# A change to a kernel

A Trainium2 kernel in raw Bass. Each change is traced through the code before it is run; then its result is given, and at the end why.

## The inputs

From the reference program:

~~~python
D_MODEL = 1024
BATCH = 1
SEQ = 512
DEPTH = 2
DEC_BATCH = 8
DEC_SEQ = 16
PAST_LEN = 256
CHUNK = 64
N_HEADS = 8
HEAD_DIM = 64
ATT_W = N_HEADS * HEAD_DIM
IDX_HEADS = 4
IDX_DIM = 64
TOPK_MAX = 256
CONV_W = 512
CONV_K = 3
D_FF = 2816
Q_BLOCK = 64
ROPE_THETA = 10000.0
EPS = 1e-6
NEG = -1e30
IDX_SCALE = (IDX_DIM ** -0.5) * (IDX_HEADS ** -0.5)
IN_SIZES = (ATT_W, ATT_W, ATT_W, IDX_HEADS * IDX_DIM, IDX_DIM, IDX_HEADS, CONV_W, CONV_W, CONV_W, 2 * D_MODEL)
W_IN_COLS = sum(IN_SIZES)
kernel_name = 'dsa_shortconv_macaron_stream_step'
_drawn_inputs = setup_inputs
def setup_inputs(seed: int = 0) -> dict:
    key = jax.random.key(seed)
    ks = jax.random.split(key, 20)
    f = jnp.float32
    def w(k, shape, fan_in):
        return jax.random.normal(k, shape, f) * (fan_in ** -0.5)
    def gain(k, shape):
        return 1.0 + 0.01 * jax.random.normal(k, shape, f)
    return {
        'x_prompt': jax.random.normal(ks[0], (BATCH, SEQ, D_MODEL), f),
        'x_sample': jax.random.normal(ks[1], (DEC_BATCH, DEC_SEQ, D_MODEL), f),
        'cache_k': jax.random.normal(ks[2], (DEPTH, DEC_BATCH, PAST_LEN, N_HEADS, HEAD_DIM), f),
        'cache_v': jax.random.normal(ks[3], (DEPTH, DEC_BATCH, PAST_LEN, N_HEADS, HEAD_DIM), f),
        'cache_kidx': jax.random.normal(ks[4], (DEPTH, DEC_BATCH, PAST_LEN, IDX_DIM), f),
        'state_conv': jax.random.normal(ks[5], (DEPTH, DEC_BATCH, CONV_K - 1, CONV_W), f),
        'ffn1_norm': gain(ks[6], (DEPTH, D_MODEL)),
        'ffn1_up': w(ks[7], (DEPTH, D_MODEL, 2 * D_FF), D_MODEL),
        'ffn1_down': w(ks[8], (DEPTH, D_FF, D_MODEL), D_FF),
        'mix_norm': gain(ks[9], (DEPTH, D_MODEL)),
        'w_in': w(ks[10], (DEPTH, D_MODEL, W_IN_COLS), D_MODEL),
        'conv_w': w(ks[11], (DEPTH, CONV_K, CONV_W), CONV_K),
        'w_branch': w(ks[12], (DEPTH, ATT_W + CONV_W, D_MODEL), ATT_W),
        'w_out': w(ks[13], (DEPTH, D_MODEL, D_MODEL), D_MODEL),
        'ffn2_norm': gain(ks[14], (DEPTH, D_MODEL)),
        'ffn2_up': w(ks[15], (DEPTH, D_MODEL, 2 * D_FF), D_MODEL),
        'ffn2_down': w(ks[16], (DEPTH, D_FF, D_MODEL), D_FF),
        'final_norm': gain(ks[17], (D_MODEL,)),
    }
def setup_inputs(seed=0):
    import zlib
    import numpy as np
    out = dict(_drawn_inputs(seed))
    spreads = {}
    factors = {'ffn1_norm': 4.025,
     'ffn2_norm': 51.784,
     'final_norm': 188.797,
     'mix_norm': 3.648,
     'cache_k': 3.185,
     'cache_v': 4.357}
    for name, (base, spread) in spreads.items():
        noise = np.random.default_rng([zlib.crc32(name.encode()), seed]).standard_normal(out[name].shape)
        drawn = base * np.exp(spread * noise) if base else spread * noise
        out[name] = __import__('jax').numpy.asarray(drawn.astype(out[name].dtype))
    for name, factor in factors.items():
        out[name] = (out[name] * factor).astype(out[name].dtype)
    return out
~~~

## The kernel

This version passes the check below. Parts that the changes do not touch are left out, as marked.

~~~python
from contextlib import ExitStack
import numpy as np
import concourse.bass as bass
from concourse import mybir
D_MODEL, SEQ, DEPTH, STREAMS, NEW, PAST = 1024, 512, 2, 8, 16, 256
HEADS, HD, ATT_W = 8, 64, 512
IDX_HEADS, CONV_W, D_FF = 4, 512, 2816
EPS = 1e-6
TOP_PROMPT = min(256, SEQ // 4)
TOP_STREAM = min(256, (PAST + NEW) // 4)
P = 128
T = SEQ + STREAMS * NEW
KEYS = PAST + NEW
HALF = T // 2
KB = D_MODEL // P
# ... lines 16 to 18 left out
AB = ATT_W // P
CB = CONV_W // P
PLAIN = 3
# ... lines 22 to 27 left out
FFN_TILES = 2 * PLAIN + KB * len(GROUPS)
Q_AT, V_AT = 3, 3 + 2 * AB + 1
PROJ = V_AT + KB // 2 + 3 * CB
PROJ_RES = 3 + 2 * AB + 1 + 3 * CB
MIX_TILES = PROJ + 3 * KB + KB
FFN1_AT, MIX_AT, FFN2_AT = 0, FFN_TILES, FFN_TILES + MIX_TILES
GATE_AT = MIX_AT + PROJ
# ... lines 35 to 37 left out
MIX_RES, GATE_RES = FFN_TILES, FFN_TILES + PROJ_RES
OUT_RES, FFN2_RES = GATE_RES + 2 * KB, GATE_RES + 3 * KB
RESULTS = FFN2_RES + FFN_TILES
# ... lines 41 to 45 left out
IDX_COLS = {1: 2 * P, 2: 3 * P, 3: 4 * P, 4: PAST + P}
# ... lines 47 to 49 left out
ATT_UNITS, ITEMS = [], []
# ... lines 51 to 56 left out
NU, NI, PAIRS = len(ATT_UNITS), len(ITEMS), HEADS // 2
ITEM_OF = [i for i, units in enumerate(ITEMS) for _ in units]
PROMPT_BEFORE = [sum(k == "prompt" for k, _, _ in ATT_UNITS[:u]) for u in range(NU)]
CONV_AT, CONV_RES = GATE_AT - 3 * CB, GATE_RES - 3 * CB
# ... lines 61 to 68 stand in the diff
LATE_CONV = 3 * CB - EARLY_CONV
ACT_SQUARES = 5
# ... lines 71 to 80 stand in the diff
B16 = mybir.dt.bfloat16
ALU = mybir.AluOpType
ACT = mybir.ActivationFunctionType
AX = mybir.AxisListType.X
def build(nc, wts, x_in, gains_in, cos_in, sin_in, ident_in, bmask_in, convw_in, state_in,
          kcache_in, vcache_in, kidx_in, y_out, k_out, v_out, ki_out, conv_out):
    ctx = ExitStack()
    with ctx:
# ... lines 89 to 97 left out
        h_hi, _ = new("h_hi", [P, KB, T], R)
        h_lo, _ = new("h_lo", [P, KB, T], R)
# ... lines 100 to 102 left out
        w_hi, w_hi_at = new("w_hi", [P, 2, KB * P], R)
# ... lines 104 to 125 left out
        sin_t, sin_at = new("sin_t", [P, T])
# ... lines 127 to 191 left out
        zero = total[:, 3:4]
        waited, _ = new("waited", [P, 6])
        warm = waited[:, 4:5]
# ... lines 195 to 215 left out
            def count(self, L, k):
                return L * self.per_layer + (k + self.ahead)
# ... lines 218 to 224 left out
        evacuated = Signal("evacuated", RESULTS, 2)
# ... lines 226 to 271 left out
        sin_done = Signal("sin_done", 11)
        roped = Signal("roped", 11)
# ... lines 274 to 303 left out
        kq_hi = Signal("kq_hi", PAIRS)
# ... lines 305 to 320 left out
        stored = Signal("stored", 16 * 3)
# ... lines 322 to 342 left out
        def _(sp):
# ... lines 344 to 356 left out
            def pair_free(L, q):
                sp.wait_ge(strip_ready["S3"].sem, strip_ready["S3"].count(L, q + 1))
                sp.wait_ge(sums_done["S4"].sem, sums_done["S4"].count(L, q + 1))
                sp.wait_ge(strip_ready["A22"].sem, strip_ready["A22"].count(L, q + 1))
            def load_pair(L, q, i, weight):
                if i >= 2:
                    pair_free(L, q - 2)
                sem, _ = pairs_landed(L, q)
# ... lines 365 to 370 stand in the diff
                n, w, q = n0 + 2 * PLAIN, w0 + 2 * PLAIN, f * NP
                for g, pairs in enumerate(SEGMENTS):
# ... lines 373 to 379 stand in the diff
                        if j < 2:
                            load(L, n + j, w + j, after_odd=q + (pairs - 1) // 2 * 2 - 1)
# ... lines 382 to 403 left out
        def _(pool):
            def low(L, k, i=0, half=None, tokens=None, alone=False):
                cols = slice(0, KB * P) if half is None else slice(half * KB * P // 2, (half + 1) * KB * P // 2)
                pool.wait_ge(hi_ready.sem, hi_ready.count(L, k + 1) + 2 * i)
                if tokens:
                    pool.wait_ge(h_ready.sem, h_ready.count(L, tokens - KB))
                s = k % 2
                ins = nc.gpsimd.tensor_tensor(w_lo[:, s, cols], w_raw[:, s, cols], w_hi[:, s, cols].bitcast(F),
                                              ALU.subtract)
                if half != 0 or alone:
                    ins.then_inc(lo_ready.sem, 1)
# ... lines 415 to 432 left out
            def convolve(L, ct, part_=None):
                u0, u1, y = tmp[:, 1, :], tap1[:, :], tmp[:, 2, :]
                u0s, u1s, ys = [z[:, SEQ:T].rearrange("p (b t) -> p b t", t=NEW) for z in (u0, u1, y)]
                pool.wait_ge(conv_scaled.sem, conv_scaled.count(L, ct + 1))
                steps = [(y[:, 1:SEQ], u1[:, 0:SEQ - 1], 0), (ys[:, :, 1:NEW], u1s[:, :, 0:NEW - 1], 0),
                         (y[:, 2:SEQ], u0[:, 0:SEQ - 2], 1), (ys[:, :, 2:NEW], u0s[:, :, 0:NEW - 2], 2),
                         (ys[:, :, 0:2], past[:, ct, :, :], 4)]
                for out, src, after in {None: steps, 0: steps[:2], 1: steps[2:]}[part_]:
                    if after:
                        pool.wait_ge(conv_step.sem, conv_step.count(L, 5 * ct + after))
                    if after == 4:
                        pool.wait_ge(conv_past.sem, conv_past.count(L, 4 * ct + 4))
                    nc.gpsimd.tensor_tensor(out, out, src, ALU.add).then_inc(conv_step.sem, 1)
# ... lines 446 to 472 left out
            for L in range(DEPTH):
# ... lines 474 to 485 left out
                low(L, CONV_AT + 3)
                convolve(L, 0)
                low(L, CONV_AT + 4)
                gate_conv(L, 0)
# ... lines 490 to 517 stand in the diff
                with pool.Fori(0, (FFN2_AT - GATE_AT - 4) // 2) as i:
                    for k in range(2):
                        low(L, GATE_AT + 4 + k, i)
                ffn(L, 1, FFN2_AT)
        @block.tensor
        def _(pe):
# ... lines 524 to 530 left out
            def linear(L, n, m, s, hi, lo, blocks=KB, before_last=None, out=None, after_block=None, frees_rows=False):
                out = res(s) if out is None else out
                pe.wait_ge(evacuated.sem, evacuated.count(L, m - 1))
# ... lines 534 to 593 left out
            def opening_pair():
                def half_products(s, w, a, c, first=False, last=False):
                    for half in range(2):
                        ins = nc.tensor.matmul(lin[s][:, half, 0:HALF], w[:, s, c * P:(c + 1) * P],
# ... lines 598 to 620 stand in the diff
                    rows = slice(32 * g, 32 * g + 32)
                    ins = nc.tensor.matmul(bank[:, g, 0:PART], pick[rows, 0:1].to_broadcast([32, P]),
                                           root_inv[rows, :], start=True, stop=True)
                ins.then_inc(spread_done.sem, 1)
# ... lines 625 to 730 left out
            def idx_unit(L, u):
# ... lines 732 to 740 left out
                else:
                    pe.wait_ge(qi_placed.sem, qi_placed.count(L, h + 1))
                    for pair in range(4):
                        cols = slice(32 * pair, 32 * pair + 32)
# ... lines 745 to 749 left out
            def logits(L, u):
                kind, a, h = ATT_UNITS[u]
                if kind == "stream":
# ... lines 753 to 759 left out
                    for c in range(AB):
                        cols = slice(32 * c, 32 * c + 32)
# ... lines 762 to 764 left out
                else:
                    n, pair = unit_columns(u), h // 2
# ... lines 767 to 791 left out
            def weigh(L, item):
# ... lines 793 to 807 left out
                else:
                    pair = h // 2
# ... lines 810 to 827 left out
            for L in range(DEPTH):
# ... lines 829 to 875 left out
                pe.wait_ge(evacuated.sem, evacuated.count(L, m - 1))
# ... lines 877 to 883 left out
                for step in range(NU + 3):
                    if step == 3:
                        pe.wait_ge(evacuated.sem, evacuated.count(L, m))
                    if step < NU and step in (ITEMS[ITEM_OF[step]][0],):
                        logits(L, step)
                    if 0 <= step - 5 < NU and ATT_UNITS[step - 5][0] == "stream":
                        turn_rows(L, step - 5)
# ... lines 891 to 897 stand in the diff
                            ins.then_inc(tile_done.sem, 1)
                    new_tile = bool(PIECES[step]) and PIECES[step][0][1] == 0
                    for tile, c in PIECES[step] if not new_tile else []:
                        piece(tile, c)
                    if 0 <= step - 2 < NU:
# ... lines 903 to 907 left out
                with pe.Fori(0, KB // 2) as jj:
                    pe.wait_ge(evacuated.sem, evacuated.count(L, GATE_RES))
                    for j2 in range(2):
                        for s in range(2):
                            if s:
                                pe.wait_ge(o_kept.sem, o_kept.count(L, NI))
                            pe.wait_ge(evacuated.sem, evacuated.count(L, GATE_RES - 1 + 2 * j2 + s + 4 * jj))
# ... lines 915 to 940 left out
        def _(act):
            def split(L, k, i=0, step=2, cols=KB * P):
                s = k % 2
                act.wait_ge(tile_done.sem, L * TILES + (k - 1) + (step * i))
                act.wait_ge(raw_in[s], L * (8 * TILES) + 16 * (k // 2 + 1) + (8 * step) * i)
                nc.scalar.activation(w_hi[:, s, 0:cols], w_raw[:, s, 0:cols], ACT.Copy).then_inc(hi_ready.sem, 1)
# ... lines 947 to 1007 left out
            def hi_tokens(L, f, k):
                rows, cols = ((0, slice(0, HALF)), (1, slice(0, HALF)), (1, slice(HALF, T)))[k]
# ... lines 1010 to 1101 left out
                            act.wait_ge(strip_ready["S1"].sem, strip_ready["S1"].count(L, NP))
# ... lines 1103 to 1107 left out
            def relu(L, u):
                n = IDX_COLS[IDX_UNITS[u][0]]
                act.wait_ge(idx_products.sem, idx_products.count(L, u + 1))
                if u >= 2:
                    act.wait_ge(idx_added.sem, idx_added.count(L, u - 1))
                nc.scalar.activation(prob[:, u % 2, 0:n], bank[:, u % 4, 0:n], ACT.Relu).then_inc(relu_done.sem, 1)
# ... lines 1114 to 1119 left out
            def place_qi(L, h):
                if h >= 2:
                    act.wait_ge(idx_products.sem, idx_products.count(L, 12 + h - 1))
                src = qiT[64 * (h % 2):64 * (h % 2) + 64, h // 2, SEQ:T].rearrange(
                    "p (pair par t) -> p pair par t", pair=4, par=2)
                for par in range(2):
                    dst = qi_diag[64 * par:64 * par + 64, h % 2, :].rearrange(
                        "p (pair two t) -> p pair two t", pair=4, two=2)[:, :, par, :]
                    ins = nc.scalar.activation(dst, src[:, :, par, :], ACT.Copy)
                ins.then_inc(qi_placed.sem, 1)
# ... lines 1130 to 1205 left out
            for L in range(DEPTH):
# ... lines 1207 to 1212 left out
                turns = 0
# ... lines 1214 to 1234 left out
                def conv_result(n, m, part_=None):
                    ct, what = divmod(n - CONV_AT, 3)
                    taps = ((tmp[:, 2, :], 2), (tap1[:, :], 1), (tmp[:, 1, :], 0))
                    if what == 1 and part_ != 1:
# ... lines 1239 to 1244 left out
                        if ct:
                            act.wait_ge(o_conv_lo.sem, o_conv_lo.count(L, ct))
                        act.wait_ge(tails_kept.sem, tails_kept.count(L, ct + 1))
                        if ct:
                            act.wait_ge(conv_step.sem, conv_step.count(L, 5 * ct))
                        for to, tap in taps[:2]:
                            nc.scalar.activation(to, tmp[:, 1, :], ACT.Copy, scale=convw[:, ct, tap:tap + 1])
                    if what == 1 and part_ != 0:
                        to, tap = taps[2]
                        nc.scalar.activation(to, tmp[:, 1, :], ACT.Copy,
                                             scale=convw[:, ct, tap:tap + 1]).then_inc(conv_scaled.sem, 1)
                    if what == 0 and ct and part_ != 1:
                        conv_hi(ct - 1)
                def turn_of(n):
# ... lines 1259 to 1263 left out
                    if n == MIX_AT + Q_AT + 2:
                        for u in range(8):
                            relu(L, u)
# ... lines 1267 to 1279 stand in the diff
                    turn_of(n)
                    if n == MIX_AT + V_AT:
                        act.wait_ge(idx_products.sem, idx_products.count(L, len(IDX_UNITS)))
                        load_cache(L, 0)
                    if n == CONV_AT + 2:
                        act.wait_ge(v_scaled.sem, v_scaled.count(L, 1))
                        act.dma_start(k_out[L], kT[:, :, :]).then_inc(stored.sem, 16)
                        act.dma_start(v_out[L], v_sb[:, :, :]).then_inc(stored.sem, 16)
                        split_kq(L, 0)
                        split_v(L, 0)
# ... lines 1290 to 1300 stand in the diff
                    m += {"rope": 1, "conv": 1, "half": 0, "v": 0}[what]
                    if n == MIX_AT + V_AT + KB // 2:
# ... lines 1303 to 1309 stand in the diff
                    if 0 <= step - 2 < NU:
                        take_turned(L, step - 2)
# ... lines 1312 to 1320 stand in the diff
                    if step % 5 == 4 and step // 5 + 2 < STREAMS:
                        act.wait_ge(pv_done.sem, pv_done.count(L, 3 * (step // 5) + 1))
                        load_cache(L, step // 5 + 2)
                    if step - 1 in LATE_DONE:
                        split(L, CONV_AT + EARLY_CONV + LATE_DONE[step - 1] + 2)
# ... lines 1326 to 1331 left out
                act.wait_ge(tails_kept.sem, tails_kept.count(L, CB))
# ... lines 1333 to 1336 left out
                with act.Fori(0, KB // 2) as jj:
                    for j2 in range(2):
                        for s in range(2):
                            if s:
                                split(L, GATE_AT + 3 * j2 + 3, jj, 6)
                            act.wait_ge(evacuated.sem, evacuated.count(L, GATE_RES + 1 + 2 * j2 + s + 4 * jj))
# ... lines 1343 to 1356 left out
        def _(dve):
# ... lines 1358 to 1399 left out
            def closing(L, n0, m0, p, factor, next_q=None):
                arm(3 * L + p)
                dve.wait_ge(armed.sem, armed.count(L, p))
                for j in range(KB):
                    dve.wait_ge(tile_done.sem, tile_done.count(L, n0 + j + 1))
                    if (L, p, j) == (DEPTH - 1, 3, KB - 1):
                        for half, signal in enumerate((half_left, evacuated.sem)):
                            cols = slice(half * HALF, (half + 1) * HALF)
# ... lines 1408 to 1416 left out
                        add_strips(*next_q, 0, "S1")
                        add_strips(*next_q, 0, "S2")
                    if next_q and j == KB - 4:
                        add_strips(*next_q, 0, "S3")
# ... lines 1421 to 1427 left out
            def add_strips(L, q, i, name):
                raw_ = raw_pair[i % 2]
                if name == "S1":
                    sem, count = pairs_landed(L, q)
                    if q:
                        dve.wait_ge(strip_ready["S1"].sem, strip_ready["S1"].count(L, q))
                    dve.wait_ge(sem, count)
                    out, a, b, op = S1_sum[:, :], raw_[:, 2, :], raw_[:, 3, :], ALU.add
                elif name == "S2":
                    dve.wait_ge(sums_done["S1"].sem, sums_done["S1"].count(L, q + 1))
                    if q >= 2:
                        dve.wait_ge(strip_ready["S4"].sem, strip_ready["S4"].count(L, q if i == 0 else q - 1))
                    out, a, b, op = S2_sum[i % 2][:, :], S1_sum[:, :], raw_[:, 0, :], ALU.subtract
                elif name == "S3":
                    out, a, b, op = raw_[:, 2, :], raw_[:, 0, :], raw_[:, 2, :], ALU.subtract
                else:
                    dve.wait_ge(strip_ready["S2"].sem, strip_ready["S2"].count(L, q + 1))
                    out, a, b, op = S2_sum[i % 2][:, :], raw_[:, 1, :], S2_sum[i % 2][:, :], ALU.subtract
                nc.vector.tensor_tensor(out, a, b, op).then_inc(sums_done[name].sem, 1)
            def lo_strip(L, q, i, name):
                src = {"S1": S1_sum[:, :], "S2": S2_sum[i % 2][:, :], "S4": S2_sum[i % 2][:, :],
                       "S3": raw_pair[i % 2][:, 2, :], "A11": raw_pair[i % 2][:, 0, :],
                       "A12": raw_pair[i % 2][:, 1, :], "A22": raw_pair[i % 2][:, 3, :]}[name]
                dve.wait_ge(strip_hi_done[name].sem, strip_hi_done[name].count(L, q + 1))
                nc.vector.tensor_tensor(strip_lo[name][:, :], src, strip_hi[name][:, :].bitcast(F),
                                        ALU.subtract).then_inc(strip_ready[name].sem, 1)
# ... lines 1454 to 1486 left out
            def lo_tokens(L, f, k):
                rows, cols = ((0, slice(0, HALF)), (1, slice(0, HALF)), (1, slice(HALF, T)))[k]
# ... lines 1489 to 1492 left out
            def first_strips(L, q):
                for name in ("S1", "S2", "S3"):
                    add_strips(L, q, 0, name)
            def first_fourth(L, q):
                dve.wait_ge(sums_done["S2"].sem, sums_done["S2"].count(L, q + 1))
                nc.vector.tensor_tensor(S4_sum[:, :], raw_pair[0][:, 1, :], S2_sum[0][:, :],
                                        ALU.subtract).then_inc(sums_done["S4"].sem, 1)
            def first_fourth_lo(L, q):
                dve.wait_ge(strip_hi_done["S4"].sem, strip_hi_done["S4"].count(L, q + 1))
                nc.vector.tensor_tensor(strip_lo["S4"][:, :], S4_sum[:, :], strip_hi["S4"][:, :].bitcast(F),
                                        ALU.subtract).then_inc(strip_ready["S4"].sem, 1)
# ... lines 1504 to 1506 left out
            def lo_last(L, f):
                dve.wait_ge(g_hi_done.sem, g_hi_done.count(L, f * FB + PLAIN))
                nc.vector.tensor_tensor(g_lo[:, PLAIN - 1, :], last_a[:, :], g_hi[:, PLAIN - 1, :].bitcast(F),
                                        ALU.subtract).then_inc(g_ready.sem, 1)
            def first_pair(L, f, q, n):
# ... lines 1512 to 1518 left out
                lo_strip(L, q, 0, "A12")
                lo_strip(L, q, 0, "S3")
                keep_u2(L, q, 0)
                add_strips(L, q + 1, 1, "S1")
                add_strips(L, q + 1, 1, "S2")
# ... lines 1524 to 1529 stand in the diff
                add_strips(L, q + 1, 1, "S4")
                lo_strip(L, q + 1, 1, "S3")
                keep_u2(L, q + 1, 1)
                dve.wait_ge(silu_done.sem, silu_done.count(L, f * FB + PLAIN))
                nc.vector.tensor_tensor(last_a[:, :], last_a[:, :], last_b[:, :], ALU.mult).then_inc(last_made.sem, 1)
# ... lines 1535 to 1551 left out
                        add_strips(L, q + i + 1, i + 1, "S1")
                        add_strips(L, q + i + 1, i + 1, "S2")
# ... lines 1554 to 1556 left out
                        add_strips(L, q + i + 1, i + 1, "S3")
# ... lines 1558 to 1579 left out
            def scale_tokens(L, f, c):
                nc.vector.scalar_tensor_tensor(out=h_scaled[c // 4][:, c % 4, :], in0=x[:, c, :], scalar=gain[:, c:c + 1],
                                               in1=r[:, :], op0=ALU.mult, op1=ALU.mult).then_inc(h_scaled_done.sem, 1)
            def add_tokens(L, f, name):
                one, two = h_scaled[0], h_scaled[1]
                early, late = slice(0, HALF), slice(HALF, T)
# ... lines 1586 to 1601 left out
            def ffn(L, f, n0, m0):
                done, q = 0, f * NP
# ... lines 1604 to 1609 stand in the diff
                    if k == 0:
                        for c in range(4):
# ... lines 1612 to 1616 left out
                    nc.vector.tensor_tensor(tmp[:, 1, :], tmp[:, 1, :], r[:, :],
                                            ALU.mult).then_inc(silu_scaled.sem, 1)
                    dve.wait_ge(silu_scaled.sem, silu_scaled.count(L, f * (PLAIN - 1) + k + 1))
# ... lines 1620 to 1626 left out
                    dve.wait_ge(g_hi_done.sem, g_hi_done.count(L, hidden + 1))
                    nc.vector.tensor_tensor(g_lo[:, k, :], tmp[:, 2, :], g_hi[:, k, :].bitcast(F),
# ... lines 1629 to 1642 stand in the diff
                    q += SEGMENTS[g]
                    if g < len(GROUPS) - 1:
                        for j in range(KB):
                            dve.wait_ge(tile_done.sem, tile_done.count(L, n0 + j + 1))
                            nc.vector.scalar_tensor_tensor(out=halves(x[:, j, :]), in0=res(j % 2), scalar=0.5,
                                                           in1=halves(x[:, j, :]), op0=ALU.mult,
                                                           op1=ALU.add).then_inc(evacuated.sem, 1)
# ... lines 1650 to 1661 left out
            def add_head(L, u):
                t, h = IDX_UNITS[u]
                dve.wait_ge(relu_done.sem, relu_done.count(L, u + 1))
                part_ = prob[:, u % 2, 0:IDX_COLS[t]]
# ... lines 1666 to 1693 left out
            def masks_from_scores(L):
# ... lines 1695 to 1702 left out
                nc.vector.tensor_scalar(s_mask[:, 0:PAST], s_scores[:, 0:PAST], -2e38, MASK, ALU.is_gt, ALU.mult)
                dve.wait_ge(own_found.sem, own_found.count(L, 1))
                nc.vector.tensor_scalar(s_mask[:, PAST:KEYS], lowest, -2e38, MASK, ALU.is_gt,
                                        ALU.mult).then_inc(masks_ready.sem, 1)
            def rope_result(L, m, out, turns, factor, between):
# ... lines 1708 to 1713 stand in the diff
                else:
                    ins = nc.vector.scalar_tensor_tensor(out=o_, in0=x_, scalar=factor, in1=c_,
                                                         op0=ALU.mult, op1=ALU.mult)
                if turns == 2:
                    ins = nc.vector.tensor_tensor(halves(out[64:P, :]), x_, c_, ALU.mult)
# ... lines 1719 to 1725 stand in the diff
                kind, a, _ = ATT_UNITS[u]
                n = unit_columns(u)
                mask = zero[:, 0:1].to_broadcast([P, n]) if kind == "stream" else masks[:, a * n // 2:a * n // 2 + n]
# ... lines 1729 to 1735 left out
            def invert(L, u):
                kind, b, _ = ATT_UNITS[u]
                to = 3 if kind == "stream" else u % 3
                if kind == "stream" and b:
                    dve.wait_ge(o_rows_out.sem, o_rows_out.count(L, b))
                dve.wait_ge(exp_done.sem, exp_done.count(L, u + 1))
                nc.vector.reciprocal(inv[:, to:to + 1], total[:, u % 3:u % 3 + 1]).then_inc(inv_done.sem, 1)
                if kind == "stream":
                    strip = strips[:, b % 2, :]
                    if b >= 2:
                        dve.wait_ge(turned.sem, turned.count(L, u - 10 + 1))
                        nc.vector.memset(strip[:, NEW * (b - 2):NEW * (b - 1)], 0.0)
                    nc.vector.tensor_copy(strip[:, NEW * b:NEW * (b + 1)],
                                          probs[u % 3][:, PAST:KEYS]).then_inc(strip_done.sem, 1)
# ... lines 1750 to 1765 left out
            def pT_lo(L, u):
                _, a, h = ATT_UNITS[u]
                nb = blocks_of(u)
                dve.wait_ge(pT_hi.sem, pT_hi.count(L, u + 1))
# ... lines 1770 to 1779 stand in the diff
                cols = slice(pair * P, (pair + 1) * P)
                dve.wait_ge(v_hi_done.sem, v_hi_done.count(L, pair + 1))
                nc.vector.tensor_tensor(v_lo[:, 0:4, cols], v_sb[:, 0:4, cols], v_hi[pair % 2][:, :, :].bitcast(F),
                                        ALU.subtract).then_inc(v_split.sem, 1)
            nc.vector.memset(ones[:, :], 1.0).then_inc(evacuated.sem, 1)
            nc.vector.memset(pick[:, :], 0.0).then_inc(evacuated.sem, 1)
            nc.vector.memset(zero[:, :], 0.0)
            nc.vector.memset(neg_max[:, :], 0.0).then_inc(mixed.sem, 1)
            dve.wait_ge(evacuated.sem, 2)
# ... lines 1789 to 1795 left out
            for j in range(KB):
                lo_block(0, 0, j)
                if 2 <= j < 2 + KB - ACT_SQUARES:
                    k = ACT_SQUARES + j - 2
                    dve.wait_ge(x_landed[k], 16)
                    nc.vector.tensor_tensor(squares[:, k, :], x[:, k, :], x[:, k, :], ALU.mult).then_inc(more_squares, 1)
            dve.wait_ge(consts_in, 16 * NCONST)
# ... lines 1803 to 1808 stand in the diff
                nc.vector.memset(masks[:, 0:P], 0.0)
                nc.vector.memset(s_scores[:, PAST + P:SLOTS], -TAKEN).then_inc(diag_cleared.sem, 1)
                dve.wait_ge(diag_cleared.sem, diag_cleared.count(L, 1))
                nc.vector.memset(masks[0:64, 64:P], MASK)
                n, m = MIX_AT, MIX_RES
                turns = 0
                def rope_next(out, factor=None, between=None):
                    nonlocal m, turns
                    rope_result(L, m, out, turns, factor, between)
                    m, turns = m + 1, turns + 1
                dve.wait_ge(tables_in.sem, tables_in.count(L, 32))
                dve.wait_ge(spread_done.sem, spread_done.count(L, 1))
                nc.vector.tensor_tensor(quarters(cos_t[:, :]), quarters(cos_t[:, :]), spread_out,
                                        ALU.mult).then_inc(tables_scaled.sem, 1)
                dve.wait_ge(tables_scaled.sem, tables_scaled.count(L, 1))
                def scale_sin():
                    nc.vector.tensor_tensor(quarters(sin_t[:, :]), quarters(sin_t[:, :]), spread_out,
                                            ALU.mult).then_inc(tables_scaled.sem, 1)
# ... lines 1827 to 1830 left out
                def qi_lo(c):
                    dve.wait_ge(idx_hi.sem, idx_hi.count(L, c + 1))
                    for par in range(2):
                        lane, other = slice(64 * par, 64 * par + 64), slice(64 - 64 * par, 128 - 64 * par)
# ... lines 1835 to 1843 left out
                def take_wi():
# ... lines 1845 to 1847 left out
                    nc.vector.scalar_tensor_tensor(
                        out=wi[:, :, :], in0=bank[:, 2, 0:TT * IDX_HEADS].rearrange("p (t h) -> p t h", t=TT),
                        scalar=(64 ** -0.5) * (IDX_HEADS ** -0.5),
                        in1=r_tok[:, :].unsqueeze(2).to_broadcast([P, TT, IDX_HEADS]),
                        op0=ALU.mult, op1=ALU.mult).then_inc(wi_ready.sem, 1)
# ... lines 1853 to 1862 stand in the diff
                for t in (1, 2, 3):
                    nc.vector.memset(scores_of(t)[0:64, IDX_COLS[t] - 64:IDX_COLS[t]], NEG)
# ... lines 1865 to 1881 left out
                nc.vector.tensor_tensor(r2[:, :], r[:, :], r[:, :], ALU.mult).then_inc(r2_done.sem, 1)
# ... lines 1883 to 1885 left out
                for t in range(TT):
                    ins = nc.vector.tensor_scalar(v_sb[:, t, :], value_banks[t], r_tok[:, t:t + 1], None, ALU.mult)
                    if t == 0:
                        ins.then_inc(evacuated.sem, 1)
                ins.then_inc(v_scaled.sem, 1)
                m += 1
                def conv_result(n, m, s):
                    ct, what = divmod(n - CONV_AT, 3)
                    if what == 0:
                        if ct:
                            dve.wait_ge(conv_gated.sem, conv_gated.count(L, ct))
# ... lines 1897 to 1899 left out
                    elif what == 1:
                        dve.wait_ge(tile_done.sem, tile_done.count(L, n + 1))
                        dve.wait_ge(evacuated.sem, evacuated.count(L, m))
                        nc.vector.tensor_tensor(halves(tmp[:, 1, :]), res(s), halves(tmp[:, 0, :]),
                                                ALU.mult).then_inc(evacuated.sem, 1)
                    else:
                        dve.wait_ge(evacuated.sem, evacuated.count(L, m))
                        leave(L, n, m, s, tmp[:, 0, :], r[:, :])
                def conv_lo(ct):
                    dve.wait_ge(o_conv_hi.sem, o_conv_hi.count(L, ct + 1))
# ... lines 1910 to 1915 stand in the diff
                        conv_lo(tile // 3 - 1)
                    for _ in range(2 if (n - 1 - CONV_AT) % 3 == 0 else 1):
                        if k < NROUNDS:
                            choose_round(L, k)
                            k += 1
# ... lines 1921 to 1942 stand in the diff
                        keep_out(L, step - 5)
                    if 0 <= step - 4 < NU and ATT_UNITS[step - 4][0] == "prompt" and step - 4 == ITEMS[ITEM_OF[step - 4]][-1]:
                        keep_out(L, step - 4)
                    if step - 3 in LATE_DONE and LATE_DONE[step - 3] % 3 == 0:
                        conv_lo((EARLY_CONV + LATE_DONE[step - 3]) // 3 - 1)
# ... lines 1948 to 1952 left out
                with dve.Fori(0, KB // 2) as jj:
                    for j2 in range(2):
# ... lines 1955 to 1958 left out
                        nc.vector.tensor_tensor(halves(tmp[:, 0, :]), bank[:, 0:2, 0:HALF], halves(tmp[:, 0, :]),
                                                ALU.mult).then_inc(mixed.sem, 1)
                        nc.vector.tensor_tensor(halves(tmp[:, 1, :]), bank[:, 2:4, 0:HALF], halves(tmp[:, 1, :]),
                                                ALU.mult).then_inc(mixed.sem, 1)
# ... lines 1963 to 1970 left out
            for j, a, b in Y_PARTS:
                part_ = quarters(x[:, j, :])[:, a:b, :]
# ... lines 1973 to 1979 left out
def kernel(x_prompt, x_sample, cache_k, cache_v, cache_kidx, state_conv, ffn1_norm, ffn1_up, ffn1_down,
# ... lines 1981 to 2007 left out
    for L in range(DEPTH):
# ... lines 2009 to 2011 left out
        cols = lambda w, j: w[:, j * P:(j + 1) * P]
# ... lines 2013 to 2037 left out
    for L in range(DEPTH):
        norms += [a["ffn1_norm"][L], a["mix_norm"][L], a["ffn2_norm"][L]]
    norms.append(a["final_norm"])
    half = HD // 2
# ... lines 2042 to 2068 left out
    for name, v_ in arrays.items():
        maps[name] = np.ascontiguousarray(v_)
        args.append(nc.dram_tensor(name, v_.shape, F, kind="ExternalInput").ap())
    for name, shape in outs.items():
        args.append(nc.dram_tensor(name, shape, F, kind="ExternalOutput").ap())
# ... lines 2074 to 2086 left out
~~~

## The check

Each version is built for the chip and then run in the instruction-level simulator with its race detector on. The run must end, and the outputs must be finite and agree with the reference within bounds. A version can fail by a data race, a semaphore race, a deadlock, NaN or inf, wrong values, a read of memory that it has not written, or a refusal by the build. The simulator fills memory that was never written with NaN and refuses most reads of bytes that still belong to an earlier tile. The race detector takes semaphore waits and drains, with what follows from them, as order. Queue order serves between TensorE's matmuls and transposes, except in the row-tile case below; on another engine it does not order a compute instruction's write after an earlier compute instruction's read, whatever the distance. It also counts as data races, when nothing orders them, two engines on one PSUM bank and 32-partition quadrant, reads included; two matmuls from different row tiles of one tiling mode into one bank and quadrant; and two Pool instructions in which different Q7 cores both read or both write the same 16 partitions, the cores being counted from each operand's start partition. A wait on an engine's compute instruction covers its earlier compute instructions. Most reads of SBUF or PSUM bytes last written under another tensor's name are refused, padding included.

## Change 1, to the kernel above

~~~diff
--- before.py
+++ after.py
@@ -61,8 +61,9 @@
 assert GATE_AT % 2 == FFN_TILES % 2 == PLAIN * 2 % 2 == TILES % 2 == RESULTS % 2 == MIX_AT % 2 == MIX_RES % 2 == CONV_AT % 2 == CONV_RES % 2 == 0
 EARLY_CONV = 6
 HALF_TILES = (Q_AT, Q_AT + 1)
-UNITS_AFTER = [0, 0, 1, 1, 1, 1, 2, 2]
-SPREAD_AFTER = 0
+UNITS_AFTER = [0, 0, 0, 1, 1, 2, 2, 2]
+SPREAD_AFTER = 1
+BOTH_TILES = 5
 SUM_BEFORE = 5
 PART = T // 4
 BEFORE_V = 5
@@ -71,10 +72,13 @@
 Y_PARTS = [(0, 0, 2), (0, 2, 4)] + [(_j, 0, 4) for _j in range(1, KB - 1)] + [(KB - 1, 0, 2), (KB - 1, 2, 4)]
 SUM_ORDER = ((0, 1, 5), (2, 6, 3, 7, 4))
 WARM_UP = 5
+DOUBLE = 30
 PIECES = [[] for _ in range(NU + 3)]
 for _i in range(LATE_CONV * KB):
-    PIECES[min(_i, NU + (_i - NU) // 3)].append(divmod(_i, KB))
+    _at = _i - (_i > DOUBLE)
+    PIECES[min(_at, NU + (_at - NU) // 3)].append(divmod(_i, KB))
 assert NU < LATE_CONV * KB <= NU + 9
+LATE_DEAL = {_t: ((2, 4 if _t == 2 else 3), (4, 5), 5) if _t < 4 else ((1, 2), (3, 4), 3) for _t in range(LATE_CONV)}
 LATE_DONE = {_s: _t for _s in range(NU + 3) for _t, _c in PIECES[_s] if _c == KB - 1}
 F = mybir.dt.float32
 R = mybir.dt.float32r
@@ -365,6 +369,7 @@
                 for j in range(2):
                     sp.dma_start(raw_pair[i % 2][:, 2 * j:2 * j + 2, :].rearrange("p a n -> p (a n)"),
                                  wts[L * WEIGHTS + weight + j]).then_inc(sem, 16)
+            load_pair(0, 0, 0, 2 * PLAIN)
             def load_ffn(L, f, n0, w0):
                 for n in range(2, 2 * PLAIN):
                     load(L, n0 + n, w0 + n)
@@ -373,7 +378,7 @@
                     for i in range(pairs):
                         if i == 1:
                             sp.wait_ge(lo_ready.sem, lo_ready.count(L, n))
-                        if i or L == f == g == 0:
+                        if i:
                             load_pair(L, q + i, i, w + 2 * i)
                     w += 2 * pairs
                     for j in range(KB):
@@ -490,28 +495,32 @@
                 low(L, CONV_AT + 5)
                 weigh_past(L, 1)
                 low(L, CONV_AT + 6)
-                convolve(L, 1)
+                convolve(L, 1, part_=0)
                 for step in range(NU + 8):
                     if 1 <= step <= NU and ATT_UNITS[step - 1][0] == "prompt":
                         normalise(L, step - 1)
+                    if step == 2:
+                        convolve(L, 1, part_=1)
                     if step in (3, 4):
                         low(L, CONV_AT + EARLY_CONV + 1, half=step - 3)
-                    if step == 5:
+                    if step == 7:
                         gate_conv(L, 1)
-                    if step == 6:
+                    if step == 8:
                         weigh_past(L, 2)
-                    for ago in range(1, 6):
+                    for ago in range(1, 7):
                         if step - ago not in LATE_DONE:
                             continue
-                        tile = EARLY_CONV + LATE_DONE[step - ago]
+                        late = LATE_DONE[step - ago]
+                        tile = EARLY_CONV + late
                         ct, what = divmod(tile, 3)
-                        if ago < 3:
-                            low(L, CONV_AT + tile + 2, half=ago - 1)
-                        elif ago < 5 and what == 1:
-                            convolve(L, ct, part_=ago - 3)
-                        elif ago == 3 and what == 2:
+                        lows, parts, gated = LATE_DEAL[late]
+                        if ago in lows:
+                            low(L, CONV_AT + tile + 2, half=lows.index(ago))
+                        if what == 1 and ago in parts:
+                            convolve(L, ct, part_=parts.index(ago))
+                        if what == 2 and ago == gated:
                             gate_conv(L, ct)
-                        elif ago == 4 and what == 2 and ct + 1 < CB:
+                        if what == 2 and ago == gated + 1 and ct + 1 < CB:
                             weigh_past(L, ct + 1)
                 low(L, GATE_AT + 2)
                 low(L, GATE_AT + 3)
@@ -598,23 +607,27 @@
                                                a[:, c, half * HALF:(half + 1) * HALF], start=first, stop=last)
                     return ins
                 for c in range(KB):
+                    tiles = range(2 if c < BOTH_TILES else 1)
                     pe.wait_ge(h_hi_done.sem, h_hi_done.count(0, c + 1 - KB))
-                    for s in range(2):
+                    for s in tiles:
                         if c == 0:
                             pe.wait_ge(hi_ready.sem, hi_ready.count(0, s + 1))
                         half_products(s, w_hi, h_hi, c, first=c == 0)
                     pe.wait_ge(h_ready.sem, h_ready.count(0, c + 1 - KB))
-                    for s in range(2):
+                    for s in tiles:
                         half_products(s, w_hi, h_lo, c)
                     for j in SUM_ORDER[c - 3] if 3 <= c < 3 + len(SUM_ORDER) else ():
                         sum_first_squares(j)
                 for s in range(2):
+                    for c in range(BOTH_TILES, KB) if s else ():
+                        half_products(s, w_hi, h_hi, c)
+                        half_products(s, w_hi, h_lo, c)
                     pe.wait_ge(lo_ready.sem, lo_ready.count(0, s + 1))
                     for c in range(KB):
-                        if s == 0 and c == SPREAD_AFTER + 1:
-                            spread_r(0, 0)
                         ins = half_products(s, w_lo, h_hi, c, last=c == KB - 1)
                     ins.then_inc(tile_done.sem, 1)
+                    if s == 0:
+                        spread_r(0, 0)
             def spread_r(L, p):
                 pe.wait_ge(newton.sem, newton.count(L, 5 * p))
                 for g in range(4):
@@ -891,7 +904,7 @@
                     def piece(tile, c):
                         n, m = CONV_AT + EARLY_CONV + tile, CONV_RES + EARLY_CONV + tile
                         if c == 0:
-                            pe.wait_ge(evacuated.sem, evacuated.count(L, m))
+                            pe.wait_ge(evacuated.sem, evacuated.count(L, m if tile else m - 1))
                             pe.wait_ge(lo_ready.sem, lo_ready.count(L, n + 1))
                         ins = passes(res(0), n % 2, c, h_hi[:, c, :], h_lo[:, c, :], c == 0, c == KB - 1)
                         if c == KB - 1:
@@ -1267,13 +1280,16 @@
                         act.wait_ge(diag_cleared.sem, diag_cleared.count(L, 1))
                         place_qi(L, 0)
                         place_qi(L, 1)
+                        relu(L, 8)
+                        relu(L, 9)
                     if n == MIX_AT + Q_AT + 3:
-                        for u in range(8, 12):
-                            relu(L, u)
+                        relu(L, 10)
+                        split(L, n + 1)
+                        relu(L, 11)
+                        place_qi(L, 2)
+                        place_qi(L, 3)
                         for h in range(IDX_HEADS):
                             relu(L, 12 + h)
-                            if h + 2 < IDX_HEADS:
-                                place_qi(L, h + 2)
                         act.dma_start(ki_out[L], kiT[0:64, :]).then_inc(stored.sem, 16)
                 for what in (["rope"] * 3 + ["half", "rope"] + ["rope"] * (2 * AB - 1) + ["v"] * (KB // 2)
                              + ["conv"] * EARLY_CONV):
@@ -1290,11 +1306,14 @@
                     if n == CONV_AT:
                         act.wait_ge(q_diag_cleared.sem, q_diag_cleared.count(L, 1))
                         place_q(L, 0)
-                    split(L, n + 2, cols=KB * P // 2 if n + 2 - MIX_AT in HALF_TILES else KB * P)
+                    if n not in (MIX_AT + Q_AT + 2, CONV_AT + EARLY_CONV - 1):
+                        split(L, n + 2, cols=KB * P // 2 if n + 2 - MIX_AT in HALF_TILES else KB * P)
                     if what == "rope":
                         swap_halves()
-                    if n == MIX_AT + 2:
+                    if n == MIX_AT + 3:
                         qi_hi(L, 1)
+                    if n == CONV_AT + 4:
+                        nc.scalar.activation(warm, zero, ACT.Exp)
                     if what == "conv":
                         conv_result(n, m)
                     n += 1
@@ -1303,7 +1322,6 @@
                         m += 1
                 act.wait_ge(masks_ready.sem, masks_ready.count(L, 1))
                 load_cache(L, 1)
-                nc.scalar.activation(warm, zero, ACT.Exp)
                 for step in range(NU + 4):
                     if 0 <= step - 4 < NU and ATT_UNITS[step - 4][0] == "stream":
                         take_rows(L, step - 4)
@@ -1312,9 +1330,11 @@
                     if step < NU:
                         kind, b, _ = ATT_UNITS[step]
                         exps(L, step)
+                        if step == 0:
+                            split(L, CONV_AT + EARLY_CONV + 1)
                         if kind == "stream" and b + 1 < STREAMS:
                             place_q(L, b + 1)
-                        if step % 10 == 3 and step // 10 + 1 < PAIRS:
+                        if step % 10 == 2 and step // 10 + 1 < PAIRS:
                             split_kq(L, step // 10 + 1)
                         if step % 10 == 6 and step // 10 + 1 < PAIRS:
                             split_v(L, step // 10 + 1)
@@ -1524,6 +1544,9 @@
                 add_strips(L, q + 1, 1, "S3")
                 lo_strip(L, q + 1, 1, "S2")
                 lo_sums(L, f, "T4")
+                if L == f == 0:
+                    lo_strip(L, q, 0, "A22")
+                    first_fourth_lo(L, q)
                 keep_u3(L, q, 0)
                 c22(L, q, 0)
                 lo_tokens(L, f, 2)
@@ -1604,6 +1627,8 @@
                 take_r(L, (0, 2)[f])
                 dve.wait_ge(r_ready.sem, r_ready.count(L, (0, 2)[f]))
                 nc.vector.memset(waited[:, 0:1], 0.0)
+                if L == f == 0:
+                    add_strips(L, q, 0, "S2")
                 for k in range(PLAIN - 1):
                     hidden = f * FB + k
                     leave(L, n0 + 2 * k, m0, 0, tmp[:, 0, :], r[:, :])
@@ -1629,14 +1654,12 @@
                                             ALU.subtract).then_inc(g_ready.sem, 1)
                     if k == 1:
                         if L == f == 0:
-                            first_strips(L, q)
+                            add_strips(L, q, 0, "S3")
                             first_fourth(L, q)
                         lo_sums(L, f, "T2")
                         lo_sums(L, f, "T1")
                         if L == f == 0:
                             lo_strip(L, q, 0, "S1")
-                            lo_strip(L, q, 0, "A22")
-                            first_fourth_lo(L, q)
                 n0, m0 = n0 + 2 * PLAIN, m0 + 2 * PLAIN
                 for g in range(len(GROUPS)):
                     segment(L, f, g, q, n0)
@@ -1708,6 +1731,8 @@
                 rows = slice(0, 64) if turns == 2 else slice(0, P)
                 other = tmp[:, turns % 2, :]
                 dve.wait_ge(swapped.sem, swapped.count(L, turns + 1))
+                if turns == 2:
+                    nc.vector.tensor_tensor(other, other, sin_t[:, :], ALU.mult).then_inc(sin_done.sem, 1)
                 x_, o_, c_ = res(m % 2)[rows], halves(out[rows, :]), halves(cos_t[rows, :])
                 if factor is None:
                     ins = nc.vector.tensor_tensor(o_, x_, c_, ALU.mult)
@@ -1719,7 +1744,8 @@
                 ins.then_inc(evacuated.sem, 1)
                 if between:
                     between()
-                nc.vector.tensor_tensor(other, other, sin_t[:, :], ALU.mult).then_inc(sin_done.sem, 1)
+                if turns != 2:
+                    nc.vector.tensor_tensor(other, other, sin_t[:, :], ALU.mult).then_inc(sin_done.sem, 1)
                 dve.wait_ge(sin_done.sem, sin_done.count(L, turns + 1))
                 nc.vector.tensor_tensor(out, out, other, ALU.add).then_inc(roped.sem, 1)
             def row_max(L, u):
@@ -1770,10 +1796,12 @@
                 nc.vector.tensor_tensor(pT[a][:, 0:nb, 1, h % 2, :],
                                         turn_banks[u % 2][:, 0:nb * P].rearrange("p (c q) -> p c q", q=P),
                                         pT[a][:, 0:nb, 0, h % 2, :].bitcast(F), ALU.subtract).then_inc(pT_split.sem, 1)
-            def lo_kq(L, pair):
+            def lo_k(L, pair):
                 dve.wait_ge(kq_hi.sem, kq_hi.count(L, pair + 1))
                 nc.vector.tensor_tensor(k_lo[:, pair, 0:SEQ], kT[:, pair, 0:SEQ], k_hi[pair % 2][:, :].bitcast(F),
                                         ALU.subtract)
+            def lo_q(L, pair):
+                dve.wait_ge(kq_hi.sem, kq_hi.count(L, pair + 1))
                 nc.vector.tensor_tensor(q_lo[:, pair, 0:SEQ], qT[:, pair, 0:SEQ], q_hi[pair % 2][:, :].bitcast(F),
                                         ALU.subtract).then_inc(kq_split.sem, 1)
             def lo_v(L, pair):
@@ -1803,6 +1831,7 @@
             nc.vector.tensor_copy(bmask[:, :], bmask_f[:, :])
             nc.vector.tensor_copy(ident_b[:, :], ident[:, :]).then_inc(ident_in_place, 1)
             reciprocal_root(0, 0)
+            add_strips(0, 0, 0, "S1")
             for L in range(DEPTH):
                 ffn(L, 0, FFN1_AT, 0)
                 nc.vector.memset(qi_diag[:, :, :], 0.0)
@@ -1853,10 +1882,10 @@
                 take_wi()
                 rope_next(qT[:, 0, :], HD ** -0.5)
                 dve.wait_ge(wi_ready.sem, wi_ready.count(L, 1))
-                for u in range(8):
+                for u in range(10):
                     add_head(L, u)
                 rope_next(qT[:, 1, :], HD ** -0.5)
-                for u in range(8, 16):
+                for u in range(10, 16):
                     add_head(L, u)
                 rope_next(qT[:, 2, :], HD ** -0.5)
                 dve.wait_ge(idx_added.sem, idx_added.count(L, 16))
@@ -1910,6 +1939,10 @@
                     nc.vector.tensor_tensor(g_lo[:, AB + ct, :], tmp[:, 2, :], g_hi[:, AB + ct, :].bitcast(F),
                                             ALU.subtract).then_inc(o_conv_lo.sem, 1)
                 for tile in range(EARLY_CONV):
+                    if tile == EARLY_CONV - 1:
+                        dve.wait_ge(stored.sem, stored.count(L, 48))
+                        lo_k(L, 0)
+                        lo_q(L, 0)
                     conv_result(n, m, m % 2)
                     n, m = n + 1, m + 1
                     if tile % 3 == 0 and tile:
@@ -1921,22 +1954,22 @@
                     if k == NROUNDS:
                         k += 1
                         masks_from_scores(L)
-                dve.wait_ge(stored.sem, stored.count(L, 48))
-                lo_kq(L, 0)
                 for step in range(NU + 4):
                     done = [tile + EARLY_CONV for tile, c in (PIECES[step] if step < NU + 3 else []) if c == KB - 1]
+                    if 0 <= step - 1 < NU:
+                        invert(L, step - 1)
                     if step < NU:
                         row_max(L, step)
                     if step == 0:
                         lo_v(L, 0)
-                    if 0 <= step - 1 < NU:
-                        invert(L, step - 1)
+                    if step % 10 == 3 and step // 10 + 1 < PAIRS:
+                        lo_k(L, step // 10 + 1)
                     for tile in done:
                         conv_result(CONV_AT + tile, CONV_RES + tile, 0)
                     if 0 <= step - 2 < NU and ATT_UNITS[step - 2][0] == "prompt":
                         pT_lo(L, step - 2)
                     if step % 10 == 4 and step // 10 + 1 < PAIRS:
-                        lo_kq(L, step // 10 + 1)
+                        lo_q(L, step // 10 + 1)
                     if step % 10 == 7 and step // 10 + 1 < PAIRS:
                         lo_v(L, step // 10 + 1)
                     if 0 <= step - 5 < NU and ATT_UNITS[step - 5][0] == "stream":
~~~

### Trace

1. The diff, in order.
- Constants: `UNITS_AFTER` keeps its total of 8, `SPREAD_AFTER` becomes 1, and `BOTH_TILES = 5` is new. `DOUBLE = 30` shifts `PIECES`, and `LATE_DEAL` is new.
- SP: `load_pair(0, 0, 0, 2 * PLAIN)` moves ahead of the loads; the loop keeps `if i`.
- Pool: `convolve(L, 1)` is split, gate and weigh steps move, and late tiles follow `LATE_DEAL`.
- PE: in the opening pair, tile 1 takes blocks 5 to 7 after tile 0, and `spread_r` follows tile 0. `piece` waits `m - 1` for tile 0.
- ACT: relu 8 and 9, two splits, `place_qi` 2 and 3, `qi_hi(L, 1)`, the Exp warm-up and `split_kq` move.
- DVE: S1, S2, A22 and S4 work of the first pair moves. In `rope_result` the sine multiply comes first for turn 2. `lo_kq` is split, ten heads precede the second q rope, and `invert` precedes `row_max`.

2. `PIECES`. The code steps attention units in tens per pair with four pairs, so NU = 40; LATE_CONV = 6 gives 48 pieces. Pieces 0 to 30 sit at their own step, 31 at 30, 32 at 31, 40 at 39, 41 to 43 at 40, 44 to 46 at 41, 47 at 42. Tile starts 0, 8, 16, 24, 32, 40 are each first in their step, so the `new_tile` test still finds them. `LATE_DONE` is {7:0, 15:1, 23:2, 30:3, 38:4, 42:5}, one tile per step.

3. Does Pool still emit every low half, in order? Tile 0: steps 9, 10. Tile 1: 17, 18, with convolve parts at 19, 20. Tile 2: 25, 27, gate 28, weigh 29, which `range(1, 7)` reaches. Tile 3: 32, 33. Tile 4: 39, 40, convolve 41, 42. Tile 5: 43, 44, gate 45, within `range(NU + 8)`. Tile 4's first piece at step 31 needs the low of steps 25 and 27, so supply leads use.

4. Can the gate at step 7 deadlock? DVE at step 7 runs `conv_result` of late tile 0, which waits `conv_gated` of 2 from Pool's `gate_conv(L, 1)` at step 7. Pool first runs `normalise(L, 6)`, which would need `invert(6)`. DVE issues `invert(L, step - 1)` before the `done` loop. That order closes it.

5. `piece` with `m - 1`: CONV_RES is even, so m = CONV_RES + 6 is even and uses `res(0)`, last used by m - 2. A count of m - 1 covers results through m - 2. The PSUM reuse is ordered.

6. Opening pair. Blocks 0 to 4 run for both tiles, 5 to 7 for tile 0 alone, then for tile 1 after `spread_r`. Tile 1 gets eight hi, eight h_lo and eight w_lo products, with start at c = 0 and stop at the last. `ins` after `spread_r` is reassigned before tile 1's `then_inc`. `spread_r` waits `newton`; the sums feeding it are issued at c = 3 and 4, earlier in the PE queue. No cycle.

7. Splits. At n = MIX_AT+5 the split of MIX_AT+7 is skipped and made at n = 6 as `split(L, n + 1)`. The split of CONV_AT+7 is skipped at CONV_AT+5 and made at step 0. The `hi_ready` order is unchanged, and Pool asks for CONV_AT+7 at step 3.

8. Index units. `relu` 9 waits `idx_added` of 8; DVE's heads 0 to 7 precede it. DVE's heads 8 and 9 need from ACT only relu 8 and 9, and relu 10 needs `idx_added` of 9. `place_qi(2)` waits product 13 and `place_qi(3)` product 14, units that of `qi_placed` need only 1 and 2. PE's placement of the units is left out; nothing printed makes a cycle.

9. First pair. S1 runs before `ffn`, S2 waits `sums_done["S1"]`, and S3 overwrites `raw_[:, 2, :]` after S2's wait has covered S1's read. `first_fourth` waits S2. `lo_strip` A22 and S4 move after `lo_sums(L, f, "T4")`. The PE order of the products is left out, as is any aliasing of `raw_pair[0]`.

10. `rope_result` for turn 2. Is the final add ordered behind both operands? For other turns the queue holds: cosine multiply into `out`, `between()`, sine multiply with `sin_done`, `dve.wait_ge(sin_done.sem, sin_done.count(L, turns + 1))`, then `tensor_tensor(out, out, other, ALU.add)`. The awaited sine instruction follows the cosine one, so the wait covers both.

For turn 2 the new order is: sine multiply with `sin_done` to 3; cosine multiply writing rows 0 to 63 of `out`; `nc.vector.tensor_tensor(halves(out[64:P, :]), x_, c_, ALU.mult)` writing rows 64 to 127; `ins.then_inc(evacuated.sem, 1)`; `between()`; the wait for `sin_done` of 3; the add reading all of `out`. The wait is on an instruction before both cosine multiplies. It covers neither, and no wait on `evacuated` is printed before the add. The Trainium skill's Vector engine page says the DRAIN does not make a same-engine read after write safe, and that the tail of a just-written tile was read stale without a semaphore.

11. Could `between()` supply the order? Its argument for turn 2 is left out. If it is `qi_lo`, its wait is on `idx_hi`, which ACT's `qi_hi` raises. `qi_hi(L, 1)` now follows `split` of MIX_AT+5, which waits for tile MIX_AT+3. If that tile goes through `linear` with m = MIX_RES+3, it waits only for results 0 and 1. Turn 2's evacuation is result 2, so that chain would not cover it.

12. The rest. `lo_k` and `lo_q` both wait `kq_hi`, and `kq_split` on `lo_q` covers `lo_k`. The `stored` wait of 48 precedes pair 0; ACT issues those stores by CONV_AT+2, before DVE's tile 5. `invert` ahead of `row_max` waits only on the previous step's exp.

13. Weighing. Counts, tiles and queues hold where printed. The add on `out` in turn 2 has lost the wait that covered its cosine operand, on DVE itself and on every schedule, in both layers. Unless the unseen `between` restores the order, the detector should report a write and a read of `out` that nothing orders. The forecast is a data race.

Verdict before the run: it fails with a data race (chance of passing: 27 in 100).

### Result

The version failed with a data race.

~~~text
RaceCondition: Single-core race (core 0)
READ(kiT_73) without proper synchronization with prior op WRITE(kiT_73) which is DVE instruction #412, but this READ is only synchronized with DVE instructions through #411.
Prior Instruction I-22682 : DVE TensorTensor out=[dt.float32@kiT_73_set:[[640, 64], [1, 640]]] in=[dt.float32@lin0_set:[[1024, 64], [512, 2], [1, 320]], dt.float32@cos_t_81_set:[[640, 64], [1, 640]]] op=AluOpType.mult 
Current Instruction I-22685 : DVE TensorTensor wait:S[sin_done]>=3 out=[dt.float32@kiT_73_set:[[640, 128], [1, 640]]] in=[dt.float32@kiT_73_set:[[640, 128], [1, 640]], dt.float32@tmp_97_set:[[1920, 128], [1, 640]]] op=AluOpType.add  update:S[roped]++1
~~~

## Trying a fix

Step 10 found this. The READ of kiT_73 is turn 2's add, whose wait sin_done>=3 reaches only DVE #411, ahead of cosine WRITE #412. The repair must cover both cosine multiplies; a wait on `evacuated`, raised by the second, does so and keeps the sine first.

~~~diff
--- before.py
+++ after.py
@@ -1747,4 +1747,6 @@
                 if turns != 2:
                     nc.vector.tensor_tensor(other, other, sin_t[:, :], ALU.mult).then_inc(sin_done.sem, 1)
+                if turns == 2:
+                    dve.wait_ge(evacuated.sem, evacuated.count(L, m + 1))
                 dve.wait_ge(sin_done.sem, sin_done.count(L, turns + 1))
                 nc.vector.tensor_tensor(out, out, other, ALU.add).then_inc(roped.sem, 1)
~~~

Result m raises `evacuated` to count m + 1 on the last cosine multiply, so the wait covers that multiply, the one before it and the sine. The next increment comes from a later DVE rope, behind the wait, so neither a semaphore race nor a cycle should follow. The remaining risk is a second fault that the first one hid: the moved first-pair strips, the earlier `lo_k` and `lo_q`, or the changed index order, whose left-out lines cannot be checked. Chance of passing: 77 in 100.

The patched version passed the check.

The pass confirms that the missing order on `out` was the only fault the check met, and that the new wait adds no deadlock or semaphore race; the patched version was not run on a chip. The patch cures the fault and keeps the sine multiply first at turn 2. It gives up nothing of the change: the add reads both cosine products, so it needs this order.

## Why change 1 failed

The rule that decides the case comes from the check: a wait on an engine's compute instruction covers that instruction and its earlier compute instructions, and no later one. Before the change the sine multiply came after the cosine ones, so the wait on `sin_done` covered all three.

Chip harm is unclear. The Trainium skill's Vector engine page says the DRAIN does not make a same-engine read after write safe, but also that one intervening DVE op removes the staleness. Its held model would hold the add too, if `between()` issues no DVE output: the last output starts at partition 64, the add's at 0.

The trace in hindsight. Step 10 decided it. One sentence of step 12 is false: `invert` does not wait only on the previous step's exp, since for a stream unit it also waits for `o_rows_out` when `b` is not 0 and for `turned` when `b >= 2`. The fault does not rest on it, and the patched version keeps `invert` ahead of `row_max`. Step 11 left open whether `between()` supplies order, as its turn 2 argument is left out; the failing run settles that it does not. Step 2's NU = 40 was inferred, as `ATT_UNITS` is left out. Steps 8 and 9 left unseen PE order open. The failing run does not settle these, but the patched version keeps those lines and met no fault there.

To carry over. When an instruction that carries a semaphore increment is moved ahead of others on its own engine, check what each wait on that semaphore used to cover through it. A later read of their output that no other wait or drain orders then needs a new one, as the read of the cosine products did here.
